# A change to a kernel

A Trainium2 kernel in Tile for eight cores. Each change is traced through the code before it is run; then its result is given, and at the end why.

## The inputs

From the reference program:

~~~python
D_MODEL = 1024
BATCH = 1
SEQ = 1024
DEPTH = 1
HEAD_DIM = 64
N_Q_HEADS = 8
N_KV_HEADS = 2
Q_PER_KV = N_Q_HEADS // N_KV_HEADS
ATTN_WIDTH = N_Q_HEADS * HEAD_DIM
KV_WIDTH = N_KV_HEADS * HEAD_DIM
ROPE_PAIRS = HEAD_DIM // 4
ROPE_THETA = 10000.0
Q_BLOCK = 128
POOL_WINDOWS = (2, 4, 8, 16)
N_POOL_GROUPS = len(POOL_WINDOWS)
POOL_WIDTH = D_MODEL - ATTN_WIDTH
POOL_GROUP_DIM = POOL_WIDTH // N_POOL_GROUPS
MIX_WIDTH = ATTN_WIDTH + POOL_WIDTH
IN_WIDTH = ATTN_WIDTH + 2 * KV_WIDTH + POOL_WIDTH
D_FF = ((8 * D_MODEL // 3 + 255) // 256) * 256
GRID_W = 64
EPS = 1e-6
kernel_name = "hybrid_gqa_axialrope_multiscale_pool_swiglu"
_drawn_inputs = setup_float32
def setup_float32(seed: int = 0) -> dict:
    key = jax.random.key(0)
    ks = jax.random.split(key, 14)
    f32 = jnp.float32
    def nrm(k, shape, fan_in):
        return jax.random.normal(k, shape, f32) * fan_in ** -0.5
    def gain(k, shape):
        return 1.0 + 0.05 * jax.random.normal(k, shape, f32)
    res_scale = (2 * DEPTH) ** -0.5
    return {
        "x": jax.random.normal(ks[0], (BATCH, SEQ, D_MODEL), f32),
        "norm1_g": gain(ks[1], (DEPTH, D_MODEL)),
        "w_in": nrm(ks[2], (DEPTH, D_MODEL, IN_WIDTH), D_MODEL),
        "q_norm_g": gain(ks[3], (DEPTH, HEAD_DIM)),
        "k_norm_g": gain(ks[4], (DEPTH, HEAD_DIM)),
        "pool_w": nrm(ks[5], (DEPTH, N_POOL_GROUPS, POOL_GROUP_DIM, POOL_GROUP_DIM), POOL_GROUP_DIM),
        "pool_b": 0.02 * jax.random.normal(ks[6], (DEPTH, N_POOL_GROUPS, POOL_GROUP_DIM), f32),
        "pool_scale": gain(ks[7], (DEPTH, POOL_WIDTH)),
        "w_out": nrm(ks[8], (DEPTH, MIX_WIDTH, D_MODEL), MIX_WIDTH) * res_scale,
        "norm2_g": gain(ks[9], (DEPTH, D_MODEL)),
        "w_gate": nrm(ks[10], (DEPTH, D_MODEL, D_FF), D_MODEL),
        "w_up": nrm(ks[11], (DEPTH, D_MODEL, D_FF), D_MODEL),
        "w_down": nrm(ks[12], (DEPTH, D_FF, D_MODEL), D_FF) * res_scale,
    }
def setup_float32(seed=0):
    import zlib
    import numpy as np
    out = dict(_drawn_inputs(seed))
    spreads = {}
    factors = {'q_norm_g': 8.0, 'k_norm_g': 8.0, 'pool_b': 5.816, 'pool_scale': 2.678, 'norm2_g': 3.146}
    for name, (base, spread) in spreads.items():
        noise = np.random.default_rng([zlib.crc32(name.encode()), seed]).standard_normal(out[name].shape)
        drawn = base * np.exp(spread * noise) if base else spread * noise
        out[name] = __import__('jax').numpy.asarray(drawn.astype(out[name].dtype))
    for name, factor in factors.items():
        out[name] = (out[name] * factor).astype(out[name].dtype)
    return out
def setup_inputs():
    return {k: jnp.asarray(v).astype(jnp.bfloat16) for k, v in setup_float32(0).items()}
~~~

## The kernel

This version passes the check below.

~~~python
import numpy as np
from concourse import bass, mybir
from concourse.masks import make_identity
from concourse.libnrt import PhysicalAddress, get_dma_mask_from_physical, logical_to_physical_core_id
BF = mybir.dt.bfloat16
F32 = mybir.dt.float32
ALU = mybir.AluOpType
ACTF = mybir.ActivationFunctionType
AX = mybir.AxisListType
EPS = 1e-6
D = 1024
FH = 1408
NF = 11
WINDOWS = (2, 4, 8, 16)
GROUPS = [list(range(8))]
def input_shard_spec():
    return {
        "x": (None, ("core_a", "core_b", "hbm"), None),
        "w_gate": (None, None, "hbm"),
        "w_up": (None, None, "hbm"),
    }
def _rope_tables():
    t = np.arange(1024)
    row = (t // 64).astype(np.float64)
    col = (t % 64).astype(np.float64)
    inv = 10000.0 ** (-np.arange(16) / 16.0)
    ar, ac = row[:, None] * inv, col[:, None] * inv
    cos = np.concatenate([np.cos(ar), np.cos(ar), np.cos(ac), np.cos(ac)], 1)
    sin = np.concatenate([-np.sin(ar), np.sin(ar), -np.sin(ac), np.sin(ac)], 1)
    return np.concatenate([cos, sin], 1).astype(np.float32)
def _pool_tables():
    S = 1024
    full = np.zeros((4, S, S), np.float64)
    for g, w in enumerate(WINDOWS):
        for t in range(S):
            lo, hi = max(t - w // 2, 0), min(t - w // 2 + w, S)
            full[g, lo:hi, t] += 1.0 / (hi - lo)
            full[g, t, t] -= 1.0
    main = np.zeros((8, 128, 4, 128))
    halo = np.zeros((8, 128, 4, 128))
    for r in range(8):
        o = slice(r * 128, r * 128 + 128)
        for g in range(4):
            main[r, :, g] = full[g, o, o]
            if r > 0:
                halo[r, (r - 1) * 16 + 8 : r * 16, g] = full[g, r * 128 - 8 : r * 128, o]
            if r < 7:
                halo[r, (r + 1) * 16 : (r + 1) * 16 + 8, g] = full[g, r * 128 + 128 : r * 128 + 136, o]
    return np.concatenate([main, halo], 2).reshape(8 * 128, 1024)
def kernel(tc, ins, outs):
    import ml_dtypes
    nc = tc.nc
    out = outs[0]
    x, w_in, w_out = ins["x"], ins["w_in"], ins["w_out"]
    w_gate, w_up, w_down = ins["w_gate"], ins["w_up"], ins["w_down"]
    rope_d = nc.inline_tensor(_rope_tables(), name="rope_table")
    pool_d = nc.inline_tensor(_pool_tables().astype(ml_dtypes.bfloat16), name="pool_table")
    with tc.sbuf_pool(name="const", bufs=1) as cp, tc.psum_pool(name="psx", bufs=1) as psx, tc.psum_pool(name="pss", bufs=2) as pss, tc.psum_pool(
        name="psm", bufs=4
    ) as psm:
        def tl(shape, dt, name):
            return cp.tile(shape, dt, name=name)
        POOL = [mybir.EngineType.Pool]
        def arms():
            for arm in tc.SwitchCoreId(POOL, n=256):
                rank = arm.logical % 8
                phys = [
                    logical_to_physical_core_id(arm.logical - rank + i, arm.node_id_4, trn_type="TRN2")
                    for i in range(8)
                ]
                assert phys[rank] == arm.pa.phys
                yield rank, phys
        def send(moves, sm=None):
            cc.remote_dma_fused(
                [
                    bass.RemoteDMATransfer(
                        dma_engine_mask=mask,
                        pieces=[
                            (
                                [src],
                                [
                                    bass.Dst(
                                        dst,
                                        rid=PhysicalAddress.from_phys(ph).rid,
                                        pnc=PhysicalAddress.from_phys(ph).pnc,
                                        write_sem=(sm or own[0]).sem,
                                    )
                                ],
                            )
                            for dst, src in pieces
                        ],
                    )
                    for ph, mask, pieces, *own in moves
                ]
            )
        def all_masks(rank, phys):
            taken, res = 0, {}
            order = sorted(range(8), key=lambda i: bin(get_dma_mask_from_physical(phys[rank], phys[i])).count("1"))
            for i in order:
                free = get_dma_mask_from_physical(phys[rank], phys[i]) & ~taken
                mine = [e for e in range(16) if free >> e & 1][:2]
                assert len(mine) == 2
                res[i] = sum(1 << e for e in mine)
                taken |= res[i]
            return res
        def to_all(pieces_of, sm, acquire):
            for rank, phys in arms():
                masks = all_masks(rank, phys)
                send([(phys[i], masks[i], pieces_of(rank)) for i in range(8)], sm)
            cc.wait_inc(sm, 16, acquire=acquire)
        def dies(rank, phys):
            near = [i for i in range(8) if get_dma_mask_from_physical(phys[rank], phys[i]) == 0xFFFF]
            far = [i for i in range(8) if i not in near]
            assert len(near) == 4 and rank in near
            return near, far
        def to_dies(pieces_of, sems, acquires):
            for rank, phys in arms():
                near, other = dies(rank, phys)
                slot = near.index(rank)
                moves, taken = [], 0
                for far, to in ((1, other), (0, near)):
                    for i in to:
                        free = get_dma_mask_from_physical(phys[rank], phys[i]) & ~taken
                        mine = [e for e in range(16) if free >> e & 1][:2]
                        assert len(mine) == 2
                        mask = sum(1 << e for e in mine)
                        taken |= mask
                        moves.append((phys[i], mask, pieces_of(far, slot), sems[far]))
                send(moves)
            for far in range(2):
                cc.wait_inc(sems[far], 8, acquire=acquires[far])
        def to_pair(dst, src, sm):
            for rank, phys in arms():
                m = get_dma_mask_from_physical(phys[rank], phys[rank ^ 1])
                assert m == 0xFFFF
                send([(phys[rank ^ 1], m, [(dst, src)])], sm)
            cc.wait_inc(sm, 16, acquire=[dst])
        def to_zero(dst_of, src, sm, acquire):
            for rank, phys in arms():
                if rank:
                    m = get_dma_mask_from_physical(phys[rank], phys[0])
                    send([(phys[0], m, [(dst_of(rank), src)])], sm)
                else:
                    n = sum(bin(get_dma_mask_from_physical(phys[i], phys[0])).count("1") for i in range(1, 8))
                    cc.wait_inc(sm, n, acquire=acquire)
        x_t = [tl([128, 512], BF, f"x_t{c}") for c in range(2)]
        wkv = tl([128, 8, 256], BF, "wkv")
        wq = [tl([128, 8, 256], BF, f"wq{g}") for g in range(2)]
        wu = [tl([128, 8, 256], BF, f"wu{g}") for g in range(2)]
        wo = tl([128, 8, D], BF, "wo")
        wg = tl([128, 8, FH], BF, "wg")
        wup = tl([128, 8, FH], BF, "wup")
        wd = tl([128, 2 * NF, D], BF, "wd")
        g_row = [tl([8, 128], BF, f"g_row{i}") for i in range(2)]
        qk_g = tl([128, 2, 64], BF, "qk_g")
        rope = tl([128, 2, 64], F32, "rope")
        ptab = tl([128, 2, 4, 128], BF, "ptab")
        pw = tl([128, 4, 128], BF, "pw")
        pbs_row = tl([8, 128], BF, "pbs_row")
        kT_all = [tl([128, 4, 2, 128], BF, f"kT_all{d}") for d in range(2)]
        v_all = [tl([128, 4, 130], BF, f"v_all{d}") for d in range(2)]
        halo = tl([128, 512], BF, "halo")
        h2T = [tl([128, n, 128], BF, f"h2T{i}") for i, n in enumerate((4, 2, 2))]
        h2P = tl([128, 8, 128], BF, "h2P")
        actT = tl([128, NF, 128], BF, "actT")
        actS = tl([128, NF, 128], BF, "actS")
        actP = tl([128, NF, 128], BF, "actP")
        rbc = tl([128, 128], F32, "rbc")
        rbcP = tl([128, 128], F32, "rbcP")
        gath = wq + wu
        def after(load, *others):
            for o in others:
                tc.add_manual_dep(
                    load.ins,
                    o.ins.name,
                    mybir.DependencyInfo(mybir.DependencyClass.Sync, mybir.DependencyReason.DATA),
                    reason="hold the load",
                )
            return load
        def late(i, o):
            tc.add_manual_dep(
                i.ins,
                o.ins.name,
                mybir.DependencyInfo(mybir.DependencyClass.NoSync, mybir.DependencyReason.DATA),
                reason="issue order",
            )
            return i
        w_in_v = w_in[0].rearrange("(k p) n -> p k n", p=128)
        for c in range(2):
            nc.sync.dma_start(out=x_t[c][:], in_=x[0, :, 512 * c : 512 * c + 512])
        nc.scalar.dma_start(out=g_row[0][:], in_=ins["norm1_g"][0, :].rearrange("(a b) -> a b", a=8))
        nc.scalar.preload_act_table_set("natural_log_exp_and_others")
        nc.sync.dma_start(out=wkv[:], in_=w_in_v[:, :, 512:768])
        pid_s = nc.sync.partition_id()
        nc.sync.dma_start(
            out=rope[:].rearrange("p a b -> p (a b)"), in_=rope_d[bass.ds(pid_s * 128, 128), :]
        )
        for g in range(2):
            nc.sync.dma_start(out=wq[g][:], in_=w_in_v[:, :, 256 * g : 256 * g + 256])
        nc.sync.dma_start(out=wu[0][:], in_=w_in_v[:, :, 768:1024])
        ident = tl([128, 128], BF, "ident")
        identf = tl([128, 128], F32, "identf")
        make_identity(nc, ident[:])
        nc.gpsimd.dma_start(out=qk_g[:, 1, :], in_=ins["k_norm_g"][0:1, :].broadcast_to([128, 64]))
        nc.gpsimd.dma_start(out=qk_g[:, 0, :], in_=ins["q_norm_g"][0:1, :].broadcast_to([128, 64]))
        nc.gpsimd.dma_start(out=g_row[1][:], in_=ins["norm2_g"][0, :].rearrange("(a b) -> a b", a=8))
        make_identity(nc, identf[:])
        warm_t = tl([128, 512], BF, "warm_t")
        eps_t = tl([128, 1], F32, "eps_t")
        qT = tl([128, 8, 128], BF, "qT")
        v_own = tl([128, 130], BF, "v_own")
        nc.vector.memset(warm_t[:].bitcast(F32), 0.0)
        nc.vector.memset(eps_t[:], EPS)
        ones2 = float(np.frombuffer(np.array([0x3F803F80], np.uint32).tobytes(), np.float32)[0])
        def fill(eng, ap, v):
            eng.memset(ap.bitcast(F32), v)
        for d in range(2):
            fill(nc.vector, kT_all[d][64:128, :, :, :].rearrange("p a b c -> p (a b c)"), ones2)
        fill(nc.vector, qT[64:128, :, :].rearrange("p a b -> p (a b)"), 0.0)
        nc.gpsimd.memset(v_own[:], 1.0)
        seq = tc.keep_in_program_order
        def mm(*a, **k):
            return seq(nc.tensor.matmul(*a, **k))
        def tr(*a):
            return seq(nc.tensor.transpose(*a))
        def warm(n):
            w = pss.tile([128, 512], F32, name="warm", tag="s1")
            for i in range(n):
                mm(w[:], warm_t[:, 0:128], warm_t[:], start=True, stop=True)
        warm(5)
        def rsqrt(dst, src, scale, bias, nm):
            ln = tl(list(src.shape), F32, nm)
            nc.scalar.activation(out=ln[:], in_=src, func=ACTF.Ln, scale=scale, bias=bias)
            return nc.scalar.activation(out=dst, in_=ln[:], func=ACTF.Exp, scale=-0.5)
        cc_cm = tc.collective(
            replica_groups=GROUPS,
            shared_outs=[t[0:64, :, :, :] for t in kT_all]
            + [t[:] for t in v_all]
            + [halo[:], h2P[:], rbcP[:]],
            sems=5,
        )
        cc = cc_cm.__enter__()
        sem = cc.sems
        gcol = [tl([128, 8], F32, f"gcol{i}") for i in range(2)]
        def put_gain(i):
            gps = psm.tile([128, 8], BF, name="gps", tag="mm")
            tr(gps[:], g_row[i][:], ident[0:8, 0:8])
            nc.vector.tensor_copy(gcol[i][:], gps[:])
        put_gain(0)
        def transposed(dst, src_of, gain):
            for j, (a, n) in enumerate(((0, 4), (4, 2), (6, 2))):
                tp = psm.tile([128, n, 128], BF, name="tp", tag="mm")
                for i in range(n):
                    tr(tp[:, i, :], src_of(a + i), ident[:])
                if j < 2:
                    last = nc.vector.tensor_mul(
                        dst[j][:], tp[:], gain[:, a : a + n].unsqueeze(2).broadcast_to([128, n, 128])
                    )
                else:
                    for i in range(n):
                        nc.scalar.activation(
                            out=dst[j][:, i, :], in_=tp[:, i, :], func=ACTF.Copy, scale=gain[:, a + i : a + i + 1]
                        )
            return last
        def block(t, k):
            return t[0][:, k, :] if k < 4 else t[(k - 2) // 2][:, k % 2, :]
        xT = [tl([128, n, 128], BF, f"xT{i}") for i, n in enumerate((4, 2, 2))]
        xt_ins = transposed(xT, lambda k: x_t[k // 4][:, k % 4 * 128 : k % 4 * 128 + 128], gcol[0])
        warm(2)
        junk = tl([128, D], BF, "junk")
        ss1 = tl([128, 2], F32, "ss1")
        for c in range(2):
            nc.scalar.activation(
                out=junk[:, 512 * c : 512 * c + 512], in_=x_t[c][:], func=ACTF.Square, accum_out=ss1[:, c : c + 1]
            )
        ms1 = tl([128, 1], F32, "ms1")
        late(nc.vector.tensor_add(ms1[:], ss1[:, 0:1], ss1[:, 1:2]), xt_ins)
        rstd1 = tl([128, 1], F32, "rstd1")
        rsqrt(rstd1[:], ms1[:], 1.0 / D, eps_t[:], "ln1")
        epsb = tl([128, 1], F32, "epsb")
        late(nc.vector.tensor_scalar(epsb[:], ms1[:], EPS / D, EPS * EPS, ALU.mult, ALU.add), xt_ins)
        tabA = tl([128, 2, 64], F32, "tabA")
        tabB = tl([128, 2, 64], F32, "tabB")
        for i in (1, 0):
            late(nc.vector.tensor_mul(tabA[:, i, :], rope[:, 0, :], qk_g[:, i, :]), xt_ins)
            for pr in range(2):
                ov = tabB[:, i, :].rearrange("p (h a b) -> p h a b", h=2, a=2)[:, :, pr, :]
                sv = rope[:, 1, :].rearrange("p (h a b) -> p h a b", h=2, a=2)[:, :, pr, :]
                gv = qk_g[:, i, :].rearrange("p (h a b) -> p h a b", h=2, a=2)[:, :, 1 - pr, :]
                late(nc.vector.tensor_mul(ov, sv, gv), xt_ins)
        def norm_rope(ps, nh, ti, dst, nm, act_after=None, dve_after=None, red_after=None):
            sq = tl([128, nh, 64], F32, nm + "sq")
            psv = ps.rearrange("p (h d) -> p h d", h=nh)
            i = nc.scalar.activation(out=sq[:], in_=psv, func=ACTF.Square)
            if act_after:
                late(i, act_after)
            t1 = tl([128, nh, 64], F32, nm + "t1")
            i = nc.vector.tensor_mul(t1[:], psv, tabA[:, ti : ti + 1, :].broadcast_to([128, nh, 64]))
            if dve_after:
                late(i, dve_after)
            ss = tl([128, nh], F32, nm + "ss")
            i = nc.vector.tensor_reduce(ss[:], sq[:], AX.X, ALU.add)
            if red_after:
                late(i, red_after)
            ex = rsqrt(ss[:], ss[:], 1.0 / 64, epsb[:], nm + "ln")
            t2 = tl([128, nh, 64], F32, nm + "t2")
            t2v = t2[:].rearrange("p h (f a b) -> p h f a b", f=2, a=2)
            pv = psv.rearrange("p h (f a b) -> p h f a b", f=2, a=2)
            tv = (
                tabB[:, ti : ti + 1, :]
                .broadcast_to([128, nh, 64])
                .rearrange("p h (f a b) -> p h f a b", f=2, a=2)
            )
            for pr in range(2):
                i = nc.vector.tensor_mul(t2v[:, :, :, pr, :], pv[:, :, :, 1 - pr, :], tv[:, :, :, pr, :])
                if red_after:
                    late(i, red_after)
            nc.vector.tensor_add(t1[:], t1[:], t2[:])
            return ex, nc.vector.tensor_mul(dst, t1[:], ss[:].unsqueeze(2).broadcast_to([128, nh, 64]))
        def proj_in(ps, w):
            for k in range(8):
                mm(ps, block(xT, k), w[:, k, :], start=(k == 0), stop=(k == 7), skip_group_check=True)
        kv_ps = psm.tile([128, 256], F32, name="kv_ps", tag="mm")
        proj_in(kv_ps[:], wkv)
        kT_own = tl([64, 2, 128], BF, "kT_own")
        k_rot = tl([128, 2, 64], BF, "k_rot")
        k_exp, k_last = norm_rope(kv_ps[:, 0:128], 2, 1, k_rot[:], "k")
        v_ins = nc.scalar.activation(
            out=v_own[:].rearrange("p (g d) -> p g d", g=2)[:, :, 0:64],
            in_=kv_ps[:, 128:256].rearrange("p (g d) -> p g d", g=2),
            func=ACTF.Copy,
            scale=rstd1[:],
        )
        late(v_ins, k_exp)
        q_ps = [psm.tile([128, 256], F32, name="q_ps", tag="mm") for g in range(2)]
        proj_in(q_ps[0][:], wq[0])
        warm(2)
        ktp = psm.tile([64, 2, 128], BF, name="ktp", tag="mm")
        for g in range(2):
            tr(ktp[:, g, :], k_rot[:, g, :], ident[:])
        hold = k_copy = nc.vector.tensor_copy(kT_own[:], ktp[:])
        to_dies(
            lambda far, sl: [(v_all[far][:, sl, :], v_own[:]), (kT_all[far][0:64, sl, :, :], kT_own[:])],
            (sem[3], sem[4]),
            [[v_all[d][:], kT_all[d][0:64, :, :, :]] for d in range(2)],
        )
        def ld(o, i, *g):
            return after(nc.sync.dma_start(out=o, in_=i), *g)
        ld(wu[1][:], w_in_v[:, :, 1024:1280], hold)
        ld(ptab[:].rearrange("p a g b -> p (a g b)"), pool_d[bass.ds(pid_s * 128, 128), :], hold)
        ld(pw[:], ins["pool_w"][0].rearrange("g c d -> c g d"), hold)
        ld(pbs_row[0:4, :], ins["pool_b"][0], hold)
        ld(pbs_row[4:8, :], ins["pool_scale"][0, :].rearrange("(a b) -> a b", a=4), hold)
        q_nat = tl([128, 8, 65], BF, "q_nat")
        u_own = tl([128, 512], BF, "u_own")
        def finish_q(g):
            norm_rope(q_ps[g][:], 4, 0, q_nat[:, 4 * g : 4 * g + 4, 0:64], f"q{g}", v_ins, k_last, k_copy)
            qtp = psm.tile([64, 4, 128], BF, name="qtp", tag="mm")
            for h in range(4):
                tr(qtp[:, h, :], q_nat[:, 4 * g + h, 0:64], ident[:])
            nc.scalar.activation(out=qT[0:64, 4 * g : 4 * g + 4, :], in_=qtp[:], func=ACTF.Copy)
        mx = tl([128, 8, 2], F32, "mx")
        xo = [psx.tile([128, 512], F32, name=f"xo{c}") for c in range(2)]
        mixT = [tl([128, 128], BF, f"mixT{k}") for k in range(8)]
        def score(hh, c):
            s1 = pss.tile([128, 512], F32, name="s1", tag="s1")
            mm(s1[:], qT[:, hh, :], kT_all[c][:, :, hh // 4, :], start=True, stop=True)
            seq(nc.vector.tensor_reduce(mx[:, hh, c : c + 1], s1[:], AX.X, ALU.max))
        def proj_x(c):
            mm(xo[c][:], ident[:], x_t[c][:], start=True, stop=False, skip_group_check=True)
        def proj_out(k, c):
            mm(
                xo[c][:],
                mixT[k][:],
                wo[:, k, 512 * c : 512 * c + 512],
                start=False,
                stop=(k == 3),
                skip_group_check=True,
            )
        proj_in(q_ps[1][:], wq[1])
        proj_x(0)
        proj_x(1)
        u_ps = psm.tile([128, 512], F32, name="u_ps", tag="mm")
        proj_in(u_ps[:, 0:256], wu[0])
        finish_q(0)
        warm(3)
        finish_q(1)
        score(0, 0)
        score(1, 0)
        proj_in(u_ps[:, 256:512], wu[1])
        hold = nc.scalar.activation(out=u_own[:], in_=u_ps[:], func=ACTF.Copy, scale=rstd1[:])
        to_all(
            lambda r: [(halo[16 * r : 16 * r + 8, :], u_own[0:8, :]), (halo[16 * r + 8 : 16 * r + 16, :], u_own[120:128, :])],
            sem[0],
            [halo[:]],
        )
        score(2, 0)
        score(3, 0)
        wo_v = w_out[0].rearrange("(k p) n -> p k n", p=128)
        wg_v = w_gate[0].rearrange("(k p) n -> p k n", p=128)
        wu_v = w_up[0].rearrange("(k p) n -> p k n", p=128)
        ld(wo[:, 4:8, :], wo_v[:, 4:8, :], hold)
        ld(wo[:, 0:4, :], wo_v[:, 0:4, :], hold)
        for a, b in ((0, 512), (512, 1024), (1024, 1408)):
            ld(wg[:, :, a:b], wg_v[:, :, a:b], hold)
            ld(wup[:, :, a:b], wu_v[:, :, a:b], hold)
        a_nat = tl([128, 8, 64], BF, "a_nat")
        def max_of(p):
            hs = slice(2 * p, 2 * p + 2)
            seq(nc.vector.tensor_reduce(q_nat[:, hs, 64:65], mx[:, hs, :].unsqueeze(2), AX.X, ALU.max, negate=True))
        def put_max(p):
            hs = slice(2 * p, 2 * p + 2)
            mps = psm.tile([65, 2, 128], BF, name="mps", tag="mm")
            for h in range(2):
                tr(mps[:, h, :], q_nat[:, 2 * p + h, :], ident[:])
            seq(nc.scalar.activation(out=qT[64:65, hs, :], in_=mps[64:65, :, :], func=ACTF.Copy))
        o_tiles = {}
        def probs(e):
            p, j = e // 4, e % 4
            s2 = psm.tile([128, 2, 2, 128], F32, name="s2", tag="mm")
            for i in range(2):
                kt = 2 * j + i
                mm(
                    s2[:, i, :, :],
                    kT_all[kt // 4][:, kt % 4, p // 2, :],
                    qT[:, 2 * p : 2 * p + 2, :],
                    start=True,
                    stop=True,
                )
            pT = cp.tile([128, 2, 2, 128], BF, name="pT", bufs=4)
            seq(nc.scalar.activation(out=pT[:], in_=s2[:], func=ACTF.Exp, scale=0.125))
            return pT
        def values(e, pT):
            p, j = e // 4, e % 4
            if j == 0:
                o_tiles[p] = psm.tile([128, 2, 65], F32, name="o_ps", tag="mm")
            o_ps = o_tiles[p]
            for i in range(2):
                kt = 2 * j + i
                for h in range(2):
                    mm(
                        o_ps[:, h, :],
                        pT[:, i, h, :],
                        v_all[kt // 4][:, kt % 4, 65 * (p // 2) : 65 * (p // 2) + 65],
                        start=(kt == 0 and h == 0),
                        stop=(kt == 7),
                        skip_group_check=True,
                    )
        def norm_out(p):
            o_ps = o_tiles[p]
            rs = tl([128, 2, 1], F32, f"rs{p}")
            seq(nc.vector.reciprocal(rs[:], o_ps[:, :, 64:65]))
            seq(
                nc.vector.tensor_mul(
                    a_nat[:, 2 * p : 2 * p + 2, :], o_ps[:, :, 0:64], rs[:].broadcast_to([128, 2, 64])
                )
            )
        def put_mix(p):
            atp = psm.tile([128, 128], BF, name="atp", tag="mm")
            tr(atp[:], a_nat[:, 2 * p : 2 * p + 2, :].rearrange("p h d -> p (h d)"), ident[:])
            seq(nc.vector.tensor_copy(mixT[p][:], atp[:]))
        pbs = tl([128, 8], F32, "pbs")
        bs = tl([128, 4], F32, "bs")
        pooledT = tl([128, 4, 128], BF, "pooledT")
        def pool_a():
            pps = psm.tile([128, 8], BF, name="pps", tag="mm")
            tr(pps[:], pbs_row[:], ident[0:8, 0:8])
            seq(nc.vector.tensor_copy(pbs[:], pps[:]))
            seq(nc.vector.tensor_mul(bs[:], pbs[:, 0:4], pbs[:, 4:8]))
            put_gain(1)
            p_ps = psm.tile([128, 4, 128], F32, name="p_ps", tag="mm")
            for g in range(4):
                mm(p_ps[:, g, :], u_own[:, 128 * g : 128 * g + 128], ptab[:, 0, g, :], start=True, stop=False)
                mm(p_ps[:, g, :], halo[:, 128 * g : 128 * g + 128], ptab[:, 1, g, :], start=False, stop=True)
            seq(nc.scalar.activation(out=pooledT[:], in_=p_ps[:], func=ACTF.Copy))
        def pool_b():
            y_ps = [psm.tile([128, 2, 128], F32, name="y_ps", tag="mm") for i in range(2)]
            for g in range(4):
                mm(y_ps[g // 2][:, g % 2, :], pw[:, g, :], pooledT[:, g, :], start=True, stop=True)
            for g in range(4):
                src = y_ps[g // 2][:, g % 2, :]
                if g < 2:
                    seq(
                        nc.scalar.activation(
                            out=mixT[4 + g][:],
                            in_=src,
                            func=ACTF.Identity,
                            scale=pbs[:, 4 + g : 5 + g],
                            bias=bs[:, g : g + 1],
                        )
                    )
                else:
                    seq(
                        nc.vector.tensor_scalar(
                            mixT[4 + g][:], src, pbs[:, g : g + 1], pbs[:, 4 + g : 5 + g], ALU.add, ALU.mult
                        )
                    )
        score(0, 1)
        score(1, 1)
        max_of(0)
        score(2, 1)
        put_max(0)
        after_probs = {
            0: lambda: (score(3, 1), max_of(1)),
            1: lambda: score(4, 0),
            2: lambda: (put_max(1), score(4, 1)),
            3: lambda: (score(5, 0), pool_a()),
            4: lambda: (score(5, 1), max_of(2), norm_out(0)),
            5: lambda: score(6, 0),
            6: lambda: (put_max(2), score(6, 1), put_mix(0)),
            7: lambda: score(7, 0),
            8: lambda: (score(7, 1), max_of(3), norm_out(1)),
            9: lambda: pool_b(),
            10: lambda: (put_max(3), put_mix(1), proj_out(0, 0)),
            11: lambda: proj_out(0, 1),
            12: lambda: (proj_out(4, 0), norm_out(2)),
            13: lambda: proj_out(4, 1),
            14: lambda: (put_mix(2), proj_out(5, 0)),
            15: lambda: proj_out(5, 1),
        }
        prev = None
        for e in range(16):
            pT = probs(e)
            if prev is not None:
                values(e - 1, prev)
            prev = pT
            after_probs[e]()
        values(15, prev)
        norm_out(3)
        for k, c in ((6, 0), (6, 1), (7, 0), (7, 1)):
            proj_out(k, c)
        put_mix(3)
        for k, c in ((1, 0), (1, 1), (2, 0), (2, 1)):
            proj_out(k, c)
        proj_out(3, 0)
        proj_out(3, 1)
        warm(2)
        x1b = [tl([128, 256], BF, f"x1b{i}") for i in range(4)]
        for i in range(4):
            src = xo[i // 2][:, 256 * (i % 2) : 256 * (i % 2) + 256]
            if i < 2:
                seq(nc.vector.tensor_copy(x1b[i][:], src))
            else:
                seq(nc.scalar.activation(out=x1b[i][:], in_=src, func=ACTF.Copy))
        transposed(h2T, lambda k: x1b[k // 2][:, k % 2 * 128 : k % 2 * 128 + 128], gcol[1])
        for rank, phys in arms():
            m = get_dma_mask_from_physical(phys[rank], phys[rank ^ 1])
            send([(phys[rank ^ 1], m, [(h2P[:, a : a + n, :], h2T[i][:]) for i, a, n in ((0, 0, 4), (1, 4, 2), (2, 6, 2))])], sem[1])
        cc.wait_inc(sem[1], 16, acquire=[h2P[:]])
        ss2 = tl([128, 2], F32, "ss2")
        for c in range(2):
            s = slice(512 * c, 512 * c + 512)
            tc.keep_in_program_order(
                nc.scalar.activation(out=junk[:, s], in_=xo[c][:], func=ACTF.Square, accum_out=ss2[:, c : c + 1])
            )
        rstd2 = tl([128, 1], F32, "rstd2")
        nc.vector.tensor_add(rstd2[:], ss2[:, 0:1], ss2[:, 1:2])
        rsqrt(rstd2[:], rstd2[:], 1.0 / D, eps_t[:], "ln2")
        def spread_rstd():
            rb = psm.tile([128, 128], F32, name="rb", tag="mm")
            mm(rb[:], rstd2[:].broadcast_to([128, 128]), identf[:], start=True, stop=True)
            hold = nc.vector.tensor_copy(rbc[:], rb[:])
            to_pair(rbcP[:], rbc[:], sem[2])
            cc_cm.__exit__(None, None, None)
            return hold
        gus = {}
        def gate_up(f, side):
            fs = slice(128 * f, 128 * f + 128)
            if side == 0:
                gus[f] = psm.tile([128, 2, 256], F32, name="gu", tag="mm")
            for wi, w in ((0, wg), (1, wup)):
                for k in range(8):
                    mm(
                        gus[f][:, wi, 128 * side : 128 * side + 128],
                        w[:, k, fs],
                        h2P[:, k, :] if side else block(h2T, k),
                        start=(k == 0),
                        stop=(k == 7),
                        skip_group_check=True,
                    )
            if side == 0:
                return
            gu = gus[f]
            sc = cp.tile([128, 2, 2, 128], F32, name="sc", bufs=3)
            for i, r in ((1, rbcP), (0, rbc)):
                nc.vector.tensor_mul(
                    sc[:, :, i, :],
                    gu[:, :, 128 * i : 128 * i + 128],
                    r[:].unsqueeze(1).broadcast_to([128, 2, 128]),
                )
            sg = cp.tile([128, 2, 128], F32, name="sg", bufs=3)
            nc.scalar.activation(out=sg[:], in_=sc[:, 0, :, :], func=ACTF.Silu)
            nc.vector.tensor_mul(actS[:, f, :], sg[:, 1, :], sc[:, 1, 1, :])
            nc.vector.tensor_mul(actT[:, f, :], sg[:, 0, :], sc[:, 1, 0, :])
            if f in (3, 7, 10):
                a = {3: 0, 7: 4, 10: 8}[f]
                i = {3: 4, 7: 5, 10: 6}[f]
                to_pair(actP[:, a : f + 1, :], actS[:, a : f + 1, :], sem[i])
        gate_up(0, 0)
        gate_up(1, 0)
        hold = spread_rstd()
        cc_cm = tc.collective(replica_groups=GROUPS, shared_outs=[actP[:]] + [t[:] for t in gath], sems=7)
        cc = cc_cm.__enter__()
        sem = cc.sems
        gate_up(2, 0)
        gate_up(0, 1)
        par = nc.sync.snap(pid_s % 2)
        own_off = nc.sync.snap(par * FH)
        oth_off = nc.sync.snap(FH - par * FH)
        wd_own = w_down[0, bass.ds(own_off, FH), :].rearrange("(f p) n -> p f n", p=128)
        wd_oth = w_down[0, bass.ds(oth_off, FH), :].rearrange("(f p) n -> p f n", p=128)
        for c in range(2):
            s = slice(512 * c, 512 * c + 512)
            ld(wd[:, 0:NF, s], wd_own[:, :, s], hold)
        for c in range(2):
            s = slice(512 * c, 512 * c + 512)
            ld(wd[:, NF : 2 * NF, s], wd_oth[:, :, s], hold)
        for f in range(3, NF):
            gate_up(f - 2, 1)
            gate_up(f, 0)
        gate_up(NF - 2, 1)
        gate_up(NF - 1, 1)
        o_sb = tl([128, 4, 256], BF, "o_sb")
        out_v = out[0].rearrange("(r p) (c n) -> p r c n", p=128, c=4)
        def down(c, half, fs=range(NF)):
            s = slice(256 * c, 256 * c + 256)
            for f in fs:
                tc.keep_in_program_order(
                    nc.tensor.matmul(
                        xo[c // 2][:, 256 * (c % 2) : 256 * (c % 2) + 256],
                        (actT, actP)[half][:, f, :],
                        wd[:, half * NF + f, s],
                        start=False,
                        stop=(half == 1 and f == NF - 1),
                        skip_group_check=True,
                    )
                )
            if half == 0:
                return
            nc.vector.tensor_copy(o_sb[:, c, :], xo[c // 2][:, 256 * (c % 2) : 256 * (c % 2) + 256])
            to_zero(lambda r: gath[c][:, r, :], o_sb[:, c, :], sem[c], [gath[c][:]])
            nc.sync.dma_start(out=out_v[:, 0, c, :], in_=o_sb[:, c, :])
            nc.sync.dma_start(out=out_v[:, 1:8, c, :], in_=gath[c][:, 1:8, :])
        down(0, 0, range(NF - 1))
        down(1, 0, range(NF - 1))
        down(0, 0, (NF - 1,))
        down(1, 0, (NF - 1,))
        for c, half in ((0, 1), (2, 0), (2, 1), (1, 1), (3, 0), (3, 1)):
            down(c, half)
        cc_cm.__exit__(None, None, None)
~~~

## The check

Each version is built for the chip and then run in the instruction-level simulator with its race detector on. The run must end, and the outputs must be finite and agree with the reference within bounds. A version can fail by a data race, a semaphore race, a deadlock, NaN or inf, wrong values, a read of memory that it has not written, or a refusal by the build. The simulator fills memory that was never written with NaN and refuses most reads of bytes that still belong to an earlier tile. Tile gives a tile its slot at its first write; tiles of one tag take their slots in the order in which the code first writes them, while other ready work may be reordered; a deadlock over slots is found when the kernel is built. The race detector takes semaphore waits and drains, with what follows from them, as order. Queue order serves between TensorE's matmuls and transposes, except in the row-tile case below; on another engine it does not order a compute instruction's write after an earlier compute instruction's read, whatever the distance. It also counts as data races, when nothing orders them, two engines on one PSUM bank and 32-partition quadrant, reads included; two matmuls from different row tiles of one tiling mode into one bank and quadrant; and two Pool instructions in which different Q7 cores both read or both write the same 16 partitions, the cores being counted from each operand's start partition. A wait on an engine's compute instruction covers its earlier compute instructions. Most reads of SBUF or PSUM bytes last written under another tensor's name are refused, padding included.

## Change 1, to the kernel above

~~~diff
--- before.py
+++ after.py
@@ -55,9 +55,7 @@
     w_gate, w_up, w_down = ins["w_gate"], ins["w_up"], ins["w_down"]
     rope_d = nc.inline_tensor(_rope_tables(), name="rope_table")
     pool_d = nc.inline_tensor(_pool_tables().astype(ml_dtypes.bfloat16), name="pool_table")
-    with tc.sbuf_pool(name="const", bufs=1) as cp, tc.psum_pool(name="psx", bufs=1) as psx, tc.psum_pool(name="pss", bufs=2) as pss, tc.psum_pool(
-        name="psm", bufs=4
-    ) as psm:
+    with tc.sbuf_pool(name="const", bufs=1) as cp, tc.psum_pool(name="psm", bufs=8) as psm:
         def tl(shape, dt, name):
             return cp.tile(shape, dt, name=name)
         POOL = [mybir.EngineType.Pool]
@@ -188,7 +186,6 @@
         w_in_v = w_in[0].rearrange("(k p) n -> p k n", p=128)
         for c in range(2):
             nc.sync.dma_start(out=x_t[c][:], in_=x[0, :, 512 * c : 512 * c + 512])
-        nc.scalar.dma_start(out=g_row[0][:], in_=ins["norm1_g"][0, :].rearrange("(a b) -> a b", a=8))
         nc.scalar.preload_act_table_set("natural_log_exp_and_others")
         nc.sync.dma_start(out=wkv[:], in_=w_in_v[:, :, 512:768])
         pid_s = nc.sync.partition_id()
@@ -197,9 +194,9 @@
         )
         for g in range(2):
             nc.sync.dma_start(out=wq[g][:], in_=w_in_v[:, :, 256 * g : 256 * g + 256])
-        nc.sync.dma_start(out=wu[0][:], in_=w_in_v[:, :, 768:1024])
         ident = tl([128, 128], BF, "ident")
         identf = tl([128, 128], F32, "identf")
+        nc.gpsimd.dma_start(out=g_row[0][:], in_=ins["norm1_g"][0, :].rearrange("(a b) -> a b", a=8))
         make_identity(nc, ident[:])
         nc.gpsimd.dma_start(out=qk_g[:, 1, :], in_=ins["k_norm_g"][0:1, :].broadcast_to([128, 64]))
         nc.gpsimd.dma_start(out=qk_g[:, 0, :], in_=ins["q_norm_g"][0:1, :].broadcast_to([128, 64]))
@@ -224,10 +221,10 @@
         def tr(*a):
             return seq(nc.tensor.transpose(*a))
         def warm(n):
-            w = pss.tile([128, 512], F32, name="warm", tag="s1")
+            w = psm.tile([128, 512], F32, name="warm", tag="mm")
             for i in range(n):
                 mm(w[:], warm_t[:, 0:128], warm_t[:], start=True, stop=True)
-        warm(5)
+        warm(4)
         def rsqrt(dst, src, scale, bias, nm):
             ln = tl(list(src.shape), F32, nm)
             nc.scalar.activation(out=ln[:], in_=src, func=ACTF.Ln, scale=scale, bias=bias)
@@ -258,20 +255,23 @@
                     )
                 else:
                     for i in range(n):
-                        nc.scalar.activation(
+                        c_ins = nc.scalar.activation(
                             out=dst[j][:, i, :], in_=tp[:, i, :], func=ACTF.Copy, scale=gain[:, a + i : a + i + 1]
                         )
-            return last
+            return last, c_ins
         def block(t, k):
             return t[0][:, k, :] if k < 4 else t[(k - 2) // 2][:, k % 2, :]
         xT = [tl([128, n, 128], BF, f"xT{i}") for i, n in enumerate((4, 2, 2))]
-        xt_ins = transposed(xT, lambda k: x_t[k // 4][:, k % 4 * 128 : k % 4 * 128 + 128], gcol[0])
+        xt_ins, xt_act = transposed(xT, lambda k: x_t[k // 4][:, k % 4 * 128 : k % 4 * 128 + 128], gcol[0])
         warm(2)
         junk = tl([128, D], BF, "junk")
         ss1 = tl([128, 2], F32, "ss1")
         for c in range(2):
-            nc.scalar.activation(
-                out=junk[:, 512 * c : 512 * c + 512], in_=x_t[c][:], func=ACTF.Square, accum_out=ss1[:, c : c + 1]
+            late(
+                nc.scalar.activation(
+                    out=junk[:, 512 * c : 512 * c + 512], in_=x_t[c][:], func=ACTF.Square, accum_out=ss1[:, c : c + 1]
+                ),
+                xt_act,
             )
         ms1 = tl([128, 1], F32, "ms1")
         late(nc.vector.tensor_add(ms1[:], ss1[:, 0:1], ss1[:, 1:2]), xt_ins)
@@ -320,14 +320,16 @@
         def proj_in(ps, w):
             for k in range(8):
                 mm(ps, block(xT, k), w[:, k, :], start=(k == 0), stop=(k == 7), skip_group_check=True)
-        kv_ps = psm.tile([128, 256], F32, name="kv_ps", tag="mm")
-        proj_in(kv_ps[:], wkv)
+        k_ps = psm.tile([128, 128], F32, name="k_ps", tag="mm")
+        proj_in(k_ps[:], wkv[:, :, 0:128])
+        v_ps = psm.tile([128, 128], F32, name="v_ps", tag="mm")
+        proj_in(v_ps[:], wkv[:, :, 128:256])
         kT_own = tl([64, 2, 128], BF, "kT_own")
         k_rot = tl([128, 2, 64], BF, "k_rot")
-        k_exp, k_last = norm_rope(kv_ps[:, 0:128], 2, 1, k_rot[:], "k")
+        k_exp, k_last = norm_rope(k_ps[:], 2, 1, k_rot[:], "k")
         v_ins = nc.scalar.activation(
             out=v_own[:].rearrange("p (g d) -> p g d", g=2)[:, :, 0:64],
-            in_=kv_ps[:, 128:256].rearrange("p (g d) -> p g d", g=2),
+            in_=v_ps[:].rearrange("p (g d) -> p g d", g=2),
             func=ACTF.Copy,
             scale=rstd1[:],
         )
@@ -346,11 +348,14 @@
         )
         def ld(o, i, *g):
             return after(nc.sync.dma_start(out=o, in_=i), *g)
+        ld(wu[0][:], w_in_v[:, :, 768:1024], hold)
         ld(wu[1][:], w_in_v[:, :, 1024:1280], hold)
         ld(ptab[:].rearrange("p a g b -> p (a g b)"), pool_d[bass.ds(pid_s * 128, 128), :], hold)
         ld(pw[:], ins["pool_w"][0].rearrange("g c d -> c g d"), hold)
         ld(pbs_row[0:4, :], ins["pool_b"][0], hold)
         ld(pbs_row[4:8, :], ins["pool_scale"][0, :].rearrange("(a b) -> a b", a=4), hold)
+        wo_v = w_out[0].rearrange("(k p) n -> p k n", p=128)
+        ld(wo[:, 4:8, :], wo_v[:, 4:8, :], hold)
         q_nat = tl([128, 8, 65], BF, "q_nat")
         u_own = tl([128, 512], BF, "u_own")
         def finish_q(g):
@@ -360,13 +365,14 @@
                 tr(qtp[:, h, :], q_nat[:, 4 * g + h, 0:64], ident[:])
             nc.scalar.activation(out=qT[0:64, 4 * g : 4 * g + 4, :], in_=qtp[:], func=ACTF.Copy)
         mx = tl([128, 8, 2], F32, "mx")
-        xo = [psx.tile([128, 512], F32, name=f"xo{c}") for c in range(2)]
+        xo = []
         mixT = [tl([128, 128], BF, f"mixT{k}") for k in range(8)]
         def score(hh, c):
-            s1 = pss.tile([128, 512], F32, name="s1", tag="s1")
+            s1 = psm.tile([128, 512], F32, name="s1", tag="mm")
             mm(s1[:], qT[:, hh, :], kT_all[c][:, :, hh // 4, :], start=True, stop=True)
             seq(nc.vector.tensor_reduce(mx[:, hh, c : c + 1], s1[:], AX.X, ALU.max))
         def proj_x(c):
+            xo.append(psm.tile([128, 512], F32, name=f"xo{c}", tag="mm"))
             mm(xo[c][:], ident[:], x_t[c][:], start=True, stop=False, skip_group_check=True)
         def proj_out(k, c):
             mm(
@@ -378,13 +384,13 @@
                 skip_group_check=True,
             )
         proj_in(q_ps[1][:], wq[1])
-        proj_x(0)
-        proj_x(1)
+        put_gain(1)
+        finish_q(0)
+        warm(2)
         u_ps = psm.tile([128, 512], F32, name="u_ps", tag="mm")
         proj_in(u_ps[:, 0:256], wu[0])
-        finish_q(0)
-        warm(3)
         finish_q(1)
+        warm(2)
         score(0, 0)
         score(1, 0)
         proj_in(u_ps[:, 256:512], wu[1])
@@ -396,12 +402,10 @@
         )
         score(2, 0)
         score(3, 0)
-        wo_v = w_out[0].rearrange("(k p) n -> p k n", p=128)
         wg_v = w_gate[0].rearrange("(k p) n -> p k n", p=128)
         wu_v = w_up[0].rearrange("(k p) n -> p k n", p=128)
-        ld(wo[:, 4:8, :], wo_v[:, 4:8, :], hold)
         ld(wo[:, 0:4, :], wo_v[:, 0:4, :], hold)
-        for a, b in ((0, 512), (512, 1024), (1024, 1408)):
+        for a, b in ((0, 512), (512, 1024)):
             ld(wg[:, :, a:b], wg_v[:, :, a:b], hold)
             ld(wup[:, :, a:b], wu_v[:, :, a:b], hold)
         a_nat = tl([128, 8, 64], BF, "a_nat")
@@ -460,58 +464,48 @@
             tr(atp[:], a_nat[:, 2 * p : 2 * p + 2, :].rearrange("p h d -> p (h d)"), ident[:])
             seq(nc.vector.tensor_copy(mixT[p][:], atp[:]))
         pbs = tl([128, 8], F32, "pbs")
-        bs = tl([128, 4], F32, "bs")
         pooledT = tl([128, 4, 128], BF, "pooledT")
-        def pool_a():
+        def put_pbs():
             pps = psm.tile([128, 8], BF, name="pps", tag="mm")
             tr(pps[:], pbs_row[:], ident[0:8, 0:8])
             seq(nc.vector.tensor_copy(pbs[:], pps[:]))
-            seq(nc.vector.tensor_mul(bs[:], pbs[:, 0:4], pbs[:, 4:8]))
-            put_gain(1)
+        def pool_a():
             p_ps = psm.tile([128, 4, 128], F32, name="p_ps", tag="mm")
             for g in range(4):
                 mm(p_ps[:, g, :], u_own[:, 128 * g : 128 * g + 128], ptab[:, 0, g, :], start=True, stop=False)
                 mm(p_ps[:, g, :], halo[:, 128 * g : 128 * g + 128], ptab[:, 1, g, :], start=False, stop=True)
             seq(nc.scalar.activation(out=pooledT[:], in_=p_ps[:], func=ACTF.Copy))
         def pool_b():
-            y_ps = [psm.tile([128, 2, 128], F32, name="y_ps", tag="mm") for i in range(2)]
+            y_ps = psm.tile([128, 4, 128], F32, name="y_ps", tag="mm")
             for g in range(4):
-                mm(y_ps[g // 2][:, g % 2, :], pw[:, g, :], pooledT[:, g, :], start=True, stop=True)
+                mm(y_ps[:, g, :], pw[:, g, :], pooledT[:, g, :], start=True, stop=True)
             for g in range(4):
-                src = y_ps[g // 2][:, g % 2, :]
-                if g < 2:
-                    seq(
-                        nc.scalar.activation(
-                            out=mixT[4 + g][:],
-                            in_=src,
-                            func=ACTF.Identity,
-                            scale=pbs[:, 4 + g : 5 + g],
-                            bias=bs[:, g : g + 1],
-                        )
+                seq(
+                    nc.vector.tensor_scalar(
+                        mixT[4 + g][:], y_ps[:, g, :], pbs[:, g : g + 1], pbs[:, 4 + g : 5 + g], ALU.add, ALU.mult
                     )
-                else:
-                    seq(
-                        nc.vector.tensor_scalar(
-                            mixT[4 + g][:], src, pbs[:, g : g + 1], pbs[:, 4 + g : 5 + g], ALU.add, ALU.mult
-                        )
-                    )
+                )
         score(0, 1)
         score(1, 1)
         max_of(0)
         score(2, 1)
+        put_pbs()
+        warm(1)
         put_max(0)
+        score(3, 1)
+        max_of(1)
         after_probs = {
-            0: lambda: (score(3, 1), max_of(1)),
-            1: lambda: score(4, 0),
-            2: lambda: (put_max(1), score(4, 1)),
-            3: lambda: (score(5, 0), pool_a()),
-            4: lambda: (score(5, 1), max_of(2), norm_out(0)),
-            5: lambda: score(6, 0),
-            6: lambda: (put_max(2), score(6, 1), put_mix(0)),
-            7: lambda: score(7, 0),
-            8: lambda: (score(7, 1), max_of(3), norm_out(1)),
-            9: lambda: pool_b(),
-            10: lambda: (put_max(3), put_mix(1), proj_out(0, 0)),
+            0: lambda: score(4, 0),
+            1: lambda: (put_max(1), score(4, 1)),
+            2: lambda: score(5, 0),
+            3: lambda: (score(5, 1), max_of(2), pool_a()),
+            4: lambda: (score(6, 0), norm_out(0)),
+            5: lambda: (put_max(2), score(6, 1)),
+            6: lambda: (score(7, 0), put_mix(0)),
+            7: lambda: (score(7, 1), max_of(3), pool_b()),
+            8: lambda: (proj_x(0), norm_out(1)),
+            9: lambda: (put_max(3), proj_x(1)),
+            10: lambda: (put_mix(1), proj_out(0, 0)),
             11: lambda: proj_out(0, 1),
             12: lambda: (proj_out(4, 0), norm_out(2)),
             13: lambda: proj_out(4, 1),
@@ -563,47 +557,40 @@
             to_pair(rbcP[:], rbc[:], sem[2])
             cc_cm.__exit__(None, None, None)
             return hold
-        gus = {}
-        def gate_up(f, side):
+        def gate_up_mm(f, side):
             fs = slice(128 * f, 128 * f + 128)
-            if side == 0:
-                gus[f] = psm.tile([128, 2, 256], F32, name="gu", tag="mm")
+            gu = psm.tile([128, 2, 128], F32, name="gu", tag="mm")
             for wi, w in ((0, wg), (1, wup)):
                 for k in range(8):
                     mm(
-                        gus[f][:, wi, 128 * side : 128 * side + 128],
+                        gu[:, wi, :],
                         w[:, k, fs],
                         h2P[:, k, :] if side else block(h2T, k),
                         start=(k == 0),
                         stop=(k == 7),
                         skip_group_check=True,
                     )
-            if side == 0:
-                return
-            gu = gus[f]
-            sc = cp.tile([128, 2, 2, 128], F32, name="sc", bufs=3)
-            for i, r in ((1, rbcP), (0, rbc)):
-                nc.vector.tensor_mul(
-                    sc[:, :, i, :],
-                    gu[:, :, 128 * i : 128 * i + 128],
-                    r[:].unsqueeze(1).broadcast_to([128, 2, 128]),
-                )
-            sg = cp.tile([128, 2, 128], F32, name="sg", bufs=3)
-            nc.scalar.activation(out=sg[:], in_=sc[:, 0, :, :], func=ACTF.Silu)
-            nc.vector.tensor_mul(actS[:, f, :], sg[:, 1, :], sc[:, 1, 1, :])
-            nc.vector.tensor_mul(actT[:, f, :], sg[:, 0, :], sc[:, 1, 0, :])
-            if f in (3, 7, 10):
+            return gu
+        def gate_up(f, side, gu=None):
+            gu = gu or gate_up_mm(f, side)
+            sc = cp.tile([128, 2, 128], F32, name="sc", bufs=4)
+            nc.vector.tensor_mul(sc[:], gu[:], (rbc, rbcP)[side][:].unsqueeze(1).broadcast_to([128, 2, 128]))
+            sg = cp.tile([128, 128], F32, name="sg", bufs=4)
+            nc.scalar.activation(out=sg[:], in_=sc[:, 0, :], func=ACTF.Silu)
+            nc.vector.tensor_mul((actT, actS)[side][:, f, :], sg[:], sc[:, 1, :])
+            if side and f in (3, 7, 10):
                 a = {3: 0, 7: 4, 10: 8}[f]
                 i = {3: 4, 7: 5, 10: 6}[f]
                 to_pair(actP[:, a : f + 1, :], actS[:, a : f + 1, :], sem[i])
-        gate_up(0, 0)
-        gate_up(1, 0)
+        gu_first = [gate_up_mm(f, 0) for f in range(2)]
         hold = spread_rstd()
-        cc_cm = tc.collective(replica_groups=GROUPS, shared_outs=[actP[:]] + [t[:] for t in gath], sems=7)
+        for f in range(2):
+            gate_up(f, 0, gu_first[f])
+        cc_cm = tc.collective(replica_groups=GROUPS, shared_outs=[actP[:]] + [t[:] for t in gath], sems=8)
         cc = cc_cm.__enter__()
         sem = cc.sems
-        gate_up(2, 0)
-        gate_up(0, 1)
+        ld(wg[:, :, 1024:1408], wg_v[:, :, 1024:1408], hold)
+        ld(wup[:, :, 1024:1408], wu_v[:, :, 1024:1408], hold)
         par = nc.sync.snap(pid_s % 2)
         own_off = nc.sync.snap(par * FH)
         oth_off = nc.sync.snap(FH - par * FH)
@@ -612,39 +599,43 @@
         for c in range(2):
             s = slice(512 * c, 512 * c + 512)
             ld(wd[:, 0:NF, s], wd_own[:, :, s], hold)
-        for c in range(2):
-            s = slice(512 * c, 512 * c + 512)
             ld(wd[:, NF : 2 * NF, s], wd_oth[:, :, s], hold)
-        for f in range(3, NF):
-            gate_up(f - 2, 1)
-            gate_up(f, 0)
-        gate_up(NF - 2, 1)
-        gate_up(NF - 1, 1)
-        o_sb = tl([128, 4, 256], BF, "o_sb")
-        out_v = out[0].rearrange("(r p) (c n) -> p r c n", p=128, c=4)
+        gate_up(2, 0)
+        for f in range(NF):
+            gate_up(f, 1)
+            if 3 <= f + 1 < NF - 2:
+                gate_up(f + 1, 0)
+        gate_up(NF - 2, 0)
+        gate_up(NF - 1, 0)
+        o_sb = tl([128, D], BF, "o_sb")
+        out_v = out[0].rearrange("(r p) n -> p r n", p=128)
+        chunks = ((0, 256), (512, 256), (256, 256), (768, 128), (896, 128))
+        gpos = (gath[0][:], gath[1][:], gath[2][:], gath[3][:, :, 0:128], gath[3][:, :, 128:256])
         def down(c, half, fs=range(NF)):
-            s = slice(256 * c, 256 * c + 256)
+            a, n = chunks[c]
             for f in fs:
-                tc.keep_in_program_order(
-                    nc.tensor.matmul(
-                        xo[c // 2][:, 256 * (c % 2) : 256 * (c % 2) + 256],
-                        (actT, actP)[half][:, f, :],
-                        wd[:, half * NF + f, s],
-                        start=False,
-                        stop=(half == 1 and f == NF - 1),
-                        skip_group_check=True,
-                    )
+                mm(
+                    xo[a // 512][:, a % 512 : a % 512 + n],
+                    (actT, actP)[half][:, f, :],
+                    wd[:, half * NF + f, a : a + n],
+                    start=False,
+                    stop=(half == 1 and f == NF - 1),
+                    skip_group_check=True,
                 )
             if half == 0:
                 return
-            nc.vector.tensor_copy(o_sb[:, c, :], xo[c // 2][:, 256 * (c % 2) : 256 * (c % 2) + 256])
-            to_zero(lambda r: gath[c][:, r, :], o_sb[:, c, :], sem[c], [gath[c][:]])
-            nc.sync.dma_start(out=out_v[:, 0, c, :], in_=o_sb[:, c, :])
-            nc.sync.dma_start(out=out_v[:, 1:8, c, :], in_=gath[c][:, 1:8, :])
-        down(0, 0, range(NF - 1))
-        down(1, 0, range(NF - 1))
-        down(0, 0, (NF - 1,))
-        down(1, 0, (NF - 1,))
-        for c, half in ((0, 1), (2, 0), (2, 1), (1, 1), (3, 0), (3, 1)):
-            down(c, half)
+            s = slice(a, a + n)
+            nc.vector.tensor_copy(o_sb[:, s], xo[a // 512][:, a % 512 : a % 512 + n])
+            to_zero(lambda r: gpos[c][:, r, :], o_sb[:, s], sem[(0, 1, 2, 3, 7)[c]], [gpos[c]])
+            nc.sync.dma_start(out=out_v[:, 0, s], in_=o_sb[:, s])
+            nc.sync.dma_start(out=out_v[:, 1:8, s], in_=gpos[c][:, 1:8, :])
+        down(0, 0, range(NF - 2))
+        down(1, 0, range(NF - 2))
+        down(0, 0, (NF - 2, NF - 1))
+        down(0, 1)
+        down(1, 0, (NF - 2, NF - 1))
+        down(1, 1)
+        for c in (2, 3, 4):
+            down(c, 0)
+            down(c, 1)
         cc_cm.__exit__(None, None, None)
~~~

### Trace

1. Hunks in order.
   - Three PSUM pools become one `psm` with `bufs=8`.
   - `g_row[0]` moves to the Pool queue, and the `wu[0]` load moves behind `hold`.
   - `warm`, `score` and `proj_x` now draw tag `mm`. `warm` counts change.
   - `transposed` returns two instructions, and the Square activations are held after `xt_act`.
   - `kv_ps` is split into `k_ps` and `v_ps`.
   - `wo[:, 4:8]` is loaded earlier. `xo` starts empty and is appended by `proj_x`. `put_gain(1)` and `finish_q(0)` move up.
   - The 1024:1408 columns of `wg` and `wup` are loaded after `spread_rstd`.
   - `bs` goes, `put_pbs` is new, `y_ps` is one tile, and the `after_probs` table is rewritten.
   - `gate_up` is split by side, with `gu`, `sc` and `sg` halved.
   - The second collective has `sems=8`. Output chunks become five, with `gpos` slices and `sem[7]`.

2. PSUM space. Every `mm` tile is at most 2 KiB per partition: `s1`, `xo`, `p_ps` and `y_ps` are 512 fp32, and `s2` is 2*2*128 fp32. Eight slots of one bank are exactly the 8 banks the Trainium skill gives. Nothing else takes PSUM, since `psx` and `pss` are gone with all their uses.

3. Can slots deadlock before the loop? From `k_ps` to the second half of `u_ps`, first writes run `k_ps, v_ps, q_ps0, warm, ktp, q_ps1, gps, qtp, warm, u_ps, qtp, warm, s1, s1`. `u_ps` is held past `proj_in(u_ps[:, 256:512], wu[1])`, until the copy into `u_own`. Between its halves come one `qtp`, one `warm` and two `s1`. Each is released by a copy, by its own matmuls or by a reduce that depends only on earlier work. No tile there needs the second half of `u_ps`, so eight slots do not close a cycle.

4. Slots in the loop. At e=4: `probs(4)` takes `s2`, `values(3)` finishes `o_tiles[0]`, then `score(6, 0)` takes a slot before `norm_out(0)`. Live tiles are `o_ps0`, one or two `s2`, and `s1`, about four. At e=8 and e=9, `proj_x` takes two slots that stay until the end, leaving six. At e=12: two `xo`, `o_ps2` until `norm_out(2)`, one or two `s2`; `o_ps3` comes at e=13. The peak is below eight. Later, `gu_first` holds two, `rb` one, `xo` two: five. The scaling of `gu_first` needs `rbc`, which comes from `rb`, and `rb` still has free slots.

5. Heads by hand, since a `put_max` must follow all four scores of its pair. Pair 0: `score(0,0)`, `(1,0)`, `(0,1)`, `(1,1)`, `max_of(0)`, then `put_max(0)` before the loop. Pair 1: `score(3, 1)` and `max_of(1)` before the loop, `put_max(1)` at e=1, first use `probs(4)`. Pair 2: scores at e=0 to 3, `max_of(2)` at 3, `put_max(2)` at 5, first use at 8. Pair 3: scores at e=4 to 7, `max_of(3)` at 7, `put_max(3)` at 9, first use at 12. No score runs after row 64 of its own head is filled.

6. Outputs of attention. `norm_out(1)` at e=8 follows `values(7)`, which is in the same trip. `norm_out(2)` at 12 follows `values(11)`. `put_mix(0)` is at 6 and `put_mix(1)` at 10, each after its `norm_out`. `pool_b` at 7 fills `mixT[4..7]`, read from e=12 on. `put_pbs` writes `pbs` before it. `bs` has no remaining reader: the form (y + b)*s replaces s*y + b*s, which is the same value.

7. Is `xo` started before it is accumulated? `proj_x(0)` at e=8 and `proj_x(1)` at e=9 both use `start=True` over 512 columns; `proj_out(0, 0)` comes at 10 and `proj_out(0, 1)` at 11. The append order gives `xo[0]` then `xo[1]`. `x_t` is never overwritten. Matmuls write PSUM in issue order by the Trainium skill's PSUM page, and `mm` keeps that order. All k from 0 to 7 appear once per half, so the sum is complete.

8. `y_ps` puts four `start=True` groups in one bank. Each clears the bits of the whole bank, as that page states, but none of the four accumulates after its single matmul, so data stays. In `gu`, the `wi=0` group ends before `wi=1` starts, which leaves the same conclusion.

9. Moved loads. `wu[0]` waits for `k_copy`, which needs `ktp`. `ktp` precedes the `wu[0]` matmuls on PE, so no cycle arises. `g_row[0]` on Pool is a plain bf16 load, read by `put_gain(0)` through a tracked tile. `g_row[1]` is loaded early and feeds `put_gain(1)`. Columns 1024:1408 serve f=8 to 10. The first reader is `gate_up(8, 1)` or `gate_up(8, 0)`, traced after the load; the load waits for the `rbc` copy, which only needs earlier work.

10. The gate loop. Side 0: f=0, 1 through `gu_first`, 2 alone, then f+1 = 3..8 inside the loop, then 9 and 10. Side 1: 0..10 in order. All eleven on both sides. `to_pair` fires at side 1, f = 3, 7, 10, covering `actS` 0:4, 4:8, 8:11, all written by then. Side 0 never sends, so the two `gate_up` calls between the collectives touch no `cc`. `tensor_mul` has one PSUM input and one SBUF input, which is legal.

11. Semaphores of the second collective: 4, 5, 6 for pairs, `(0, 1, 2, 3, 7)` for chunks; eight distinct ones, each waited on once. The count `n` at rank 0 does not depend on chunk width.

12. Do chunks 3 and 4 clash in `gath[3]`? `gpos[3]` is columns 0:128 and `gpos[4]` is 128:256, so the remote writes are disjoint. `acquire` names the slice that the following store reads, in columns that `shared_outs` already covers. Partial acquires of `actP` have the same form. The bytes stay under the name `wu1`.

13. Output coverage: 0–256, 512–768, 256–512, 768–896, 896–1024 is 1024 columns with no gap. `down` for chunks 0 and 1: f 0..8, then 9 and 10, then half 1; the rest run whole. A copy out of an `xo` bank and the next chunk's matmul into it are ordered by bank-level tracking. SBUF shrinks: `sc` from 6144 to 4096 bytes, `sg` from 3072 to 2048.

14. New order edges: the Squares after `xt_act`, both on ScalarE. The copies need only `gcol[0]` and the transposes, so the edge is acyclic.

15. No fault followed through to a failure. The riskiest new access is the pair of chunk writes into `gath[3]`, closed by the disjoint `gpos` slices and `sem[(0, 1, 2, 3, 7)[c]]`. Next is `xo` in the shared rotation, closed by the live counts of step 4. The forecast is a pass; what remains is how the slot allocator handles long-lived tiles in one tag.

Verdict before the run: it passes the check (chance of passing: 86 in 100).

### Result

The version passed the check.

## Why change 1 passed

A near version read memory that it had not written, or went out of bounds:

~~~text
concourse.bass_interp.WorkerFailure: Worker process crashed during simulation: 1 (exit code 1), 2 (exit code 1), 3 (exit code 1), 4 (exit code 1), 5 (exit code 1), 6 (exit code 1), 7 (exit code 1), 8 (exit code 1)
Worker 1 raised RuntimeError: Attempt to read data for sbuf tensor rbc_130 (id: 36) accessed memory that's uninitialized
(The other workers' errors are in this exception's `raised`, and on stderr.)
~~~

From that version to this one:

~~~diff
--- before.py
+++ after.py
@@ -558,5 +558,5 @@
             cc_cm.__exit__(None, None, None)
             return hold
-        def gate_up(f, side):
+        def gate_up_mm(f, side):
             fs = slice(128 * f, 128 * f + 128)
             gu = psm.tile([128, 2, 128], F32, name="gu", tag="mm")
@@ -571,4 +571,7 @@
                         skip_group_check=True,
                     )
+            return gu
+        def gate_up(f, side, gu=None):
+            gu = gu or gate_up_mm(f, side)
             sc = cp.tile([128, 2, 128], F32, name="sc", bufs=4)
             nc.vector.tensor_mul(sc[:], gu[:], (rbc, rbcP)[side][:].unsqueeze(1).broadcast_to([128, 2, 128]))
@@ -580,7 +583,8 @@
                 i = {3: 4, 7: 5, 10: 6}[f]
                 to_pair(actP[:, a : f + 1, :], actS[:, a : f + 1, :], sem[i])
-        gate_up(0, 0)
-        gate_up(1, 0)
+        gu_first = [gate_up_mm(f, 0) for f in range(2)]
         hold = spread_rstd()
+        for f in range(2):
+            gate_up(f, 0, gu_first[f])
         cc_cm = tc.collective(replica_groups=GROUPS, shared_outs=[actP[:]] + [t[:] for t in gath], sems=8)
         cc = cc_cm.__enter__()
~~~

The riskiest place is the first scaling of the gate tiles. The change moves it from side 1 to every side, so f = 0 and f = 1 on side 0 now read `rbc` themselves through `(rbc, rbcP)[side]`. The only write of `rbc` is `nc.vector.tensor_copy(rbc[:], rb[:])` inside `spread_rstd`.

Tile takes dependencies from accesses in the order in which the code makes them, so a read written before its producer gets no wait on it. Here `gate_up_mm` issues only the matmuls, `hold = spread_rstd()` comes next, and only then does `gate_up(f, 0, gu_first[f])` multiply by `rbc`.

The near version called `gate_up(0, 0)` and `gate_up(1, 0)`, scaling included, before `spread_rstd()`. Its message, `sbuf tensor rbc_130` "accessed memory that's uninitialized", names exactly that tile; the only read of `rbc` that the near version places before that write is the `tensor_mul` into `sc`. The rule comes from the code order and the message.

In the kernel before the change, `gate_up(0, 0)` also preceded `spread_rstd()`, but `if side == 0: return` kept `rbc` out of it. Both orders let the side 0 matmuls of f = 0 and f = 1 run while the second norm's factor is prepared.

On a chip. No chip run of this version is shown, and a pass in the simulator leaves that open.

The trace in hindsight. Step 4 came nearest to the deciding point: "The scaling of `gu_first` needs `rbc`, which comes from `rb`". It used that fact for slots only and never set the `tensor_mul` against the write of `rbc` in code order. Step 10 placed the two `gate_up` calls between the collectives, hence after `spread_rstd()`, without drawing that conclusion. Step 15 named the `gath[3]` slices and the `xo` rotation as the riskiest; both are closed by printed lines, but the near run points elsewhere. The pass settles step 15's doubt about slots for long-lived tiles, as far as the build goes.

To carry over. When a split or reordered helper begins to read a tile that another helper fills, check that the call making the first write stands before the first read in code order, because Tile adds no wait for a producer written later.
